# A change to a kernel

A Trainium2 kernel in raw Bass. Each change is traced through the code before it is run; then its result is given, and at the end why.

## The inputs

From the reference program:

~~~python
D_MODEL = 1024
BATCH = 1
SEQ = 256
DEPTH = 2
N_MIXERS = 2
N_POOL_LAYERS = (DEPTH + 1) // 2
N_ATTN_LAYERS = DEPTH // 2
ALPHA = (2.0 * DEPTH) ** 0.25
BETA = (8.0 * DEPTH) ** -0.25
LN_EPS = 1e-5
POOL_WINDOWS = (2, 4, 8, 16)
N_GROUPS = len(POOL_WINDOWS)
GROUP_W = D_MODEL // N_GROUPS
HEAD_DIM = 64
N_HEADS = D_MODEL // (2 * HEAD_DIM)
V_DIM = 2 * HEAD_DIM
D_ATTN = N_HEADS * V_DIM
Q_BLOCK = 128
NUM_BUCKETS = 32
MAX_EXACT = NUM_BUCKETS // 2
MAX_DISTANCE = 128
D_FF = ((int(math.ceil(8 * D_MODEL / 3)) + 255) // 256) * 256
DEPTH_2 = 1
N_HEADS_A = 8
N_HEADS_B = 8
D_A = N_HEADS_A * HEAD_DIM
D_B = N_HEADS_B * HEAD_DIM
N_IDX_HEADS = 8
IDX_DIM = 64
D_RNN = 512
N_RNN_BLOCKS = 8
RNN_BLOCK = D_RNN // N_RNN_BLOCKS
CONV_WIDTH = 4
LRU_C = 8.0
D_FF_2 = 4 * D_MODEL
MOBA_BLOCK = 256
MOBA_TOPK = 3
DSA_MAX_TOPK = 256
N_BUCKETS = 32
N_BRANCHES = 3
N_ATTN_HEADS = N_HEADS_A + N_HEADS_B
EPS = 1e-6
NEG = -1e30
D_IN = sum(IN_SPLITS)
_drawn_inputs = setup_inputs
def setup_inputs(seed=0):
    out = dict(first_inputs(seed))
    for name, value in second_inputs(seed + 1).items():
        if name != "x":
            out[name + "_2"] = value
    return out
def setup_inputs(seed=0):
    import zlib
    import numpy as np
    out = dict(_drawn_inputs(seed))
    spreads = {}
    factors = {'pool_scale': 4.373, 'subln_g': 5.042, 'b_r_2': 8.0, 'b_i_2': 6.576}
    for name, (base, spread) in spreads.items():
        noise = np.random.default_rng([zlib.crc32(name.encode()), seed]).standard_normal(out[name].shape)
        drawn = base * np.exp(spread * noise) if base else spread * noise
        out[name] = __import__('jax').numpy.asarray(drawn.astype(out[name].dtype))
    for name, factor in factors.items():
        out[name] = (out[name] * factor).astype(out[name].dtype)
    return out
~~~

## The kernel

This version passes the check below. Parts that the changes do not touch are left out, as marked.

~~~python
import math
from contextlib import ExitStack
import numpy as np
import concourse.bass as bass
from concourse import mybir
F32 = mybir.dt.float32
F32R = mybir.dt.float32r
ALU = mybir.AluOpType
ACT = mybir.ActivationFunctionType
P = 128
SEQ = 256
NT = SEQ // P
D = 1024
KT = D // P
DFF = 2816
DFF2 = 4096
DEPTH = 2
ALPHA = (2.0 * DEPTH) ** 0.25
LN_EPS = 1e-5
EPS = 1e-6
WINDOWS = (2, 4, 8, 16)
NG = len(WINDOWS)
# ... lines 23 to 25 left out
LAMBDA_INIT = 0.8 - 0.6 * math.exp(-0.3)
NBUCK = 32
MAXD = 128
D_RNN = 512
CT = D_RNN // P
LRU_C = 8.0
# ... lines 32 to 44 left out
SLOTS = 3
# ... lines 46 to 54 left out
U_QI = U_FFN[1] + 3 * NCH
# ... lines 56 to 59 left out
U_XC = U_MOBA + 4
U_DSA = U_XC + 2
U_YC = U_DSA + 4
# ... lines 63 to 66 left out
A_MOBA, A_DSA, A_END = 8, 12, 16
# ... lines 68 to 93 left out
ROWS = {}
# ... lines 95 to 98 left out
    ROWS[_name] = (_row, _n)
# ... lines 100 to 110 left out
def pool_matrices():
    m = np.zeros((P, NG, 384), np.float32)
    for g, w in enumerate(WINDOWS):
# ... lines 114 to 120 left out
def constants():
# ... lines 122 to 124 left out
    return {"c_onehot": one, "c_vecmask": mask, "c_pool": pool_matrices(), "c_causal": causal,
            "c_ident": np.eye(P, dtype=np.float32)}
def build(nc, t, out):
    with ExitStack() as ctx:
        def sb(name, shape, dt=F32):
            return ctx.enter_context(nc.sbuf_tensor(name, shape, dt))
        def sem(name):
            return ctx.enter_context(nc.semaphore(name))
# ... lines 133 to 135 left out
        x = sb("x_rows", [P, NT, D])
        x_hi = sb("x_hi", [P, KT, SEQ], F32R)
        x_lo = sb("x_lo", [P, KT, SEQ], F32R)
        table = sb("table", [P, 16, SEQ])
        gb = sb("gb", [P, 2, D])
# ... lines 141 to 144 left out
        lru_c = sb("lru_c", [P, 2 * CT])
        sp = sb("sp", [P, 4, CT])
        neg_lam = sb("neg_lam", [P, 1])
        e_lam = sb("e_lam", [P, 2])
        sub_gain = sb("sub_gain", [P, 1])
        wi_s = sb("wi_s", [P, NT, IDX_HEADS])
        stats = sb("stats", [P, NT, 2, 6])
        mv = sb("mv", [P, NT, 2])
# ... lines 153 to 162 left out
        def view(at, *dims):
            n = int(np.prod(dims))
            v = arena[:, at:at + n]
            if len(dims) == 2:
                v = v.rearrange("p (a b) -> p a b", a=dims[0])
            if len(dims) == 3:
                v = v.rearrange("p (a b c) -> p a b c", a=dims[0], b=dims[1])
            return v
        ffn_e, ffn_t, ffn_h = view(0, 512), view(512, 512), view(1024, 512)
        h_hi = arena_r[:, 0:512].rearrange("p (a b) -> p a b", a=2)
        h_lo = arena_r[:, 512:1024].rearrange("p (a b) -> p a b", a=2)
        pool_m, pool_w, pool_d = view(0, NG, 384), view(2048, NG, 2, 256), view(4096, KT, SEQ)
# ... lines 175 to 178 left out
        xf, nbuf = view(8192, KT, SEQ), view(10240, NT, D)
        v1, o1 = view(0, NT, D), view(2048, NT, D)
        qk = [view(4096 + 512 * i, 2, SEQ) for i in range(2)]
        logit, prob_e, prob, prob_t = view(5120, 2, 384), view(5888, 2, 384), view(6656, 2, 384), view(7424, 2, 384)
        v_a, v_b = view(0, NT, 512), view(1024, NT, 512)
        qi, ki, dots = view(2048, 4, SEQ), view(3072, SEQ), view(3328, 2, 384)
        score, work, chosen = view(8192, 384), view(8576, 384), view(8960, 384)
        y_hi = arena_r[:, 0:3072].rearrange("p (b k n) -> p b k n", b=3, k=4)
        y_lo = arena_r[:, 3072:6144].rearrange("p (b k n) -> p b k n", b=3, k=4)
        xc, conv, yc, wri = view(9344, CT, 260), view(10384, CT, SEQ), view(11408, CT, SEQ), view(12432, 2, CT, P)
        gr, gi, ra, rt = (view(4096 + 1024 * i, CT, SEQ) for i in range(4))
        rq, gl = view(12432, CT, SEQ), view(8192, CT, SEQ)
        head_scr, sq_scr = view(8192, NT, P), view(8192, NT, D)
        merged, sig, prod = view(0, KT, SEQ), view(2048, 4, SEQ), view(3072, 4, SEQ)
        bank = [ctx.enter_context(nc.psum_tensor(f"bank{i}", [P, 512], F32)) for i in range(8)]
        vec_dram = nc.dram_tensor("bias_vectors", (24, P, 384), F32, kind="Internal").ap()
# ... lines 195 to 197 left out
        unit_done = sem("unit_done")
        gate_read = sem("gate_read")
        up_read = sem("up_read")
        tanh_done = sem("tanh_done")
        h_rounded = sem("h_rounded")
        h_ready = sem("h_ready")
        relu_done = sem("relu_done")
        sq_done = sem("sq_done")
        m_rounded = sem("m_rounded")
        m_ready = sem("m_ready")
        x_in = sem("x_in")
        small_in = sem("small_in")
        pool_in = sem("pool_in")
        vec_out = sem("vec_out")
# ... lines 212 to 218 stand in the diff
        pe_start = sem("pe_start")
        v_start = sem("v_start")
# ... lines 221 to 226 stand in the diff
        s_link = sem("s_link")
        var_ready = sem("var_ready")
        rstd_ready = sem("rstd_ready")
        ss_ready = sem("ss_ready")
        z_ready = sem("z_ready")
        n_ready = sem("n_ready")
        n_turned = sem("n_turned")
# ... lines 234 to 269 left out
        merged_ready = sem("merged_ready")
        merged_rounded = sem("merged_rounded")
        out_ready = sem("out_ready")
        stored = sem("stored")
        block = ctx.enter_context(nc.Block())
        def half(h):
            return slice(h * 512, (h + 1) * 512)
# ... lines 277 to 282 stand in the diff
            return w[k0 * P:(k0 + nk) * P, c0:c0 + nc_].rearrange("(k p) c -> p k c", p=P)
        def load(eng, unit, slot, parts, waits=True):
            if waits:
                eng.wait_ge(lo_done, unit - (SLOTS - 1))
            for dst, src in parts:
                eng.dma_start(dst, src).then_inc(raw_in[slot], 16)
        def halved(slot, src):
            a, b = src.shape[1:]
            dst = raw[slot][:, 0:a * b].rearrange("p (a b) -> p a b", a=a)
            return [(dst[:, h * a // 2:(h + 1) * a // 2, :], src[:, h * a // 2:(h + 1) * a // 2, :]) for h in (0, 1)]
        def load_unit(eng, unit, src):
            load(eng, unit, unit % SLOTS, halved(unit % SLOTS, src), unit >= SLOTS)
        def load_heads(eng, unit, w, q0, k0):
            dst = part(raw, unit % SLOTS, KT)
            load(eng, unit, unit % SLOTS, [(dst[:, :, h * P:(h + 1) * P], by_rows(w, 0, KT, c, P))
                                           for h, c in enumerate((q0, k0))])
        def load_ffn(eng, f):
            u0 = U_FFN[f]
            gate, up, down = t["w_gate"][f], t["w_up"][f], t["w_down"][f]
            load_unit(eng, u0, by_rows(gate, 0, KT, 0, CH))
            load_unit(eng, u0 + 1, by_rows(up, 0, KT, 0, CH))
            first = 1
            if u0 == 0:
                load_unit(eng, 2, by_rows(gate, 0, KT, CH, CH))
                load_unit(eng, 3, by_rows(up, 0, KT, CH, CH))
                load_unit(eng, 4, by_rows(down, 0, 2, 0, D))
# ... lines 309 to 317 left out
            load_unit(eng, u0 + 3 * NCH - 1, by_rows(down, DFF // P - 2, 2, 0, D))
        def load_mlp(eng):
            up, down = t["w_up_2"], t["w_down_2"]
            load_unit(eng, U_MLP, by_rows(up, 0, KT, 0, CH))
# ... lines 322 to 324 left out
                    unit = i * 6 + (U_MLP + 1 + 2 * j)
                    load(eng, unit, slots[2 * j], halved(
                        slots[2 * j], up[:, bass.ds(i * (3 * CH) + (j + 1) * CH, CH)].rearrange(
                            "(k p) c -> p k c", p=P)))
                    load(eng, unit + 1, slots[2 * j + 1], halved(
                        slots[2 * j + 1], down[bass.ds(i * (3 * CH) + j * CH, CH), :].rearrange(
                            "(k p) c -> p k c", p=P)))
# ... lines 332 to 340 stand in the diff
                load_unit(eng, U_V + j, by_rows(w, 2 * j, 2, 2 * D, D))
            for h in range(HEADS):
                load_heads(eng, U_HEAD + h, w, h * VD, D + h * VD)
            for j in range(4):
                load_unit(eng, U_WO + j, by_rows(t["w_o"], 2 * j, 2, 0, D))
            load_ffn(eng, 1)
            w = t["w_in_2"]
            for j in range(2):
                load_unit(eng, U_QI + j, by_rows(w, 0, KT, O_QI + 256 * j, 256))
            load_unit(eng, U_KI, by_rows(w, 0, KT, O_KI, 72))
# ... lines 351 to 356 left out
            for j in range(2):
                load_unit(eng, U_XC + j, by_rows(w, 0, KT, O_XC + 256 * j, 256))
            for j in range(4):
                load_heads(eng, U_DSA + j, w, O_QB + P * j, O_KB + P * j)
            for j in range(2):
                load_unit(eng, U_YC + j, by_rows(w, 0, KT, O_YC + 256 * j, 256))
            for c in range(6):
                half, b = c // 3, c % 3
                for j in range(2):
                    load_unit(eng, U_GATE + 3 * c + j, by_rows(w, 0, KT, O_GT + b * D + half * 512 + j * 256, 256))
                load_unit(eng, U_GATE + 3 * c + 2,
                          by_rows(t[("w_pa_2", "w_pb_2", "w_pc_2")[b]], 0, 4, half * 512, 512))
            for j in range(4):
                load_unit(eng, U_WO2 + j, by_rows(t["w_o_2"], 2 * j, 2, 0, D))
            load_mlp(eng)
            for i in range(NT):
                eng.wait_ge(out_ready, i + 1)
                eng.dma_start(out[i * P:(i + 1) * P, :], x[:, i, :]).then_inc(stored, 16)
            eng.wait_ge(stored, 16 * NT)
            eng.wait_ge(vec_out, 16)
        def mm(*a, **k):
            return nc.tensor.matmul(*a, skip_group_check=True, **k)
        def three(out_, w, w_rest, a, a_rest, start, stop):
# ... lines 380 to 386 stand in the diff
                for k in range(nk):
                    c = slice(j * P, (j + 1) * P)
                    last = three(o, whi[:, k, c], wlo[:, k, c], hi[:, k, :], lo[:, k, :], k == 0, k == nk - 1)
            return last
        def first_project(eng, slot, rounds):
            whi, wlo = (part(w, slot, KT) for w in (w_hi, w_lo))
            for half in range(2):
                eng.wait_ge(x_ready, 2 * rounds + half + 1)
                for j, o in enumerate(two4):
                    for k in range(4 * half, 4 * half + 4):
                        c = slice(j * P, (j + 1) * P)
                        last = three(o, whi[:, k, c], wlo[:, k, c], x_hi[:, k, :], x_lo[:, k, :],
                                     (j, k) == (0, 0), k == KT - 1)
            return last
        def row_phase(eng, unit, rounds):
            for j in range(4):
# ... lines 403 to 406 left out
                if j < 3:
                    last = rows(slot, acc, x_hi, x_lo, 2 * j, 2, D, j == 0, False)
# ... lines 409 to 411 left out
        def rows(slot, banks, hi, lo, k0, nk, width, first, final):
            whi, wlo = (part(w, slot, nk) for w in (w_hi, w_lo))
            for i in range(NT):
                for k in range(nk):
                    a, al = (v[:, k0 + k, i * P:(i + 1) * P] for v in (hi, lo))
                    start, stop = first and k == 0, final and k == nk - 1
                    cols = [slice(n * 512, (n + 1) * 512) for n in range(width // 512)]
                    for n, c in enumerate(cols):
                        mm(banks[i][n], a, whi[:, k, c], start=start, stop=False)
                    for n, c in enumerate(cols):
                        mm(banks[i][n], a, wlo[:, k, c], start=False, stop=False)
                    for n, c in enumerate(cols):
                        last = mm(banks[i][n], al, whi[:, k, c], start=False, stop=stop)
            return last
        def last_rows(slot, hi, lo, k0):
            whi, wlo = (part(w, slot, 2) for w in (w_hi, w_lo))
            for i in range(NT):
                for n in range(2):
                    c, tok = slice(n * 512, (n + 1) * 512), slice(i * P, (i + 1) * P)
                    for k in range(2):
                        last = three(acc[i][n], hi[:, k0 + k, tok], lo[:, k0 + k, tok], whi[:, k, c], wlo[:, k, c],
                                     False, k == 1)
                    if (i, n) != (NT - 1, 1):
                        last.then_inc(rows_done, 1)
            return last
        def quarter_done(eng, phase, units, i, h):
            if (i, h) == (NT - 1, 1):
# ... lines 439 to 441 left out
        acc = [[bank[0][:, :], bank[1][:, :]], [bank[2][:, :], bank[3][:, :]]]
        two4 = [bank[4][:, 0:256], bank[4][:, 256:512]]
        two5 = [bank[5][:, 0:256], bank[5][:, 256:512]]
        def pe_norm(eng, ev, src):
            for i in range(NT):
                for h in range(2):
                    eng.wait_ge(n_ready, 4 * ev + 2 * i + h + 1)
                    for k in range(4):
                        last = nc.tensor.transpose(bank[4 + 2 * i + h][:, k * P:(k + 1) * P],
                                                   src[:, i, (4 * h + k) * P:(4 * h + k + 1) * P], ident[:, :])
                    last.then_inc(n_turned, 1)
        def pe_ffn(eng, f, rounds):
# ... lines 454 to 460 left out
            def down(i, unit, slot, first, final):
# ... lines 462 to 465 left out
                else:
                    last = rows(slot, acc, h_hi, h_lo, 0, 2, D, first, False)
# ... lines 468 to 479 left out
        def pe_mlp(eng):
# ... lines 481 to 484 left out
            def down(i, unit, slot, first, final):
# ... lines 486 to 489 left out
                else:
                    last = rows(slot, acc, h_hi, h_lo, 0, 2, D, first, False)
# ... lines 492 to 515 left out
        def pe_score(eng, a, unit):
# ... lines 517 to 520 left out
            for m in range(2):
                s, r = bank[2 * (a % 2) + m], slice(m * DH, (m + 1) * DH)
                mm(s[:, 0:P], q_k[r, 0, 0:P], q_k[r, 1, 0:P], start=True, stop=True)
                last = mm(s[:, P:384], q_k[r, 0, P:SEQ], q_k[r, 1, 0:SEQ], start=True, stop=True)
            last.then_inc(scored, 1)
        def pe_apply(eng, a):
# ... lines 527 to 532 left out
            if a < A_MOBA:
                h = slice(a * VD, (a + 1) * VD)
                mm(bank[5][:, 0:P], prob_t[:, 0, 0:P], v1[:, 0, h], start=True, stop=True)
                mm(bank[5][:, P:SEQ], prob_t[:, 0, P:SEQ], v1[:, 0, h], start=True, stop=False)
                last = mm(bank[5][:, P:SEQ], prob_t[:, 0, SEQ:384], v1[:, 1, h], start=False, stop=True)
            else:
                v = v_a if a < A_DSA else v_b
                for m in range(2):
                    hd = 2 * ((a - A_MOBA) % 4) + m
                    o, h = bank[5][m * DH:(m + 1) * DH, :], slice(hd * DH, (hd + 1) * DH)
                    mm(o[:, 0:SEQ], v[:, 0, h], prob_t[:, m, 0:SEQ], start=True, stop=False)
                    last = mm(o[:, P:SEQ], v[:, 1, h], prob_t[:, m, SEQ:384], start=False, stop=True)
            last.then_inc(applied, 1)
        def pe_dots(eng, g):
            if g >= 1:
                eng.wait_ge(dots_relu, 2 * g)
            for m in range(2):
                r, s = slice(m * DH, (m + 1) * DH), bank[2 + m]
                mm(s[:, 0:P], qi[r, g, 0:P], ki[r, 0:P], start=True, stop=True)
                last = mm(s[:, P:384], qi[r, g, P:SEQ], ki[r, 0:SEQ], start=True, stop=True)
            last.then_inc(dotted, 1)
        def pe_mixer(eng):
            score_unit = {step_of(u): u for u in range(U_QI, U_GATE)}
            for unit, apply, score_step in TURNS:
# ... lines 557 to 564 left out
                if unit == U_KI:
                    whi, wlo = (part(w, s, KT) for w in (w_hi, w_lo))
                    for k in range(KT):
                        three(bank[4][:, 0:SEQ], whi[:, k, 0:P], wlo[:, k, 0:P], x_hi[:, k, :], x_lo[:, k, :],
                              k == 0, k == KT - 1)
                    for i in range(NT):
                        c, tk = slice(P, P + IDX_HEADS), slice(i * P, (i + 1) * P)
                        for k in range(KT):
                            last = three(bank[4][:, 256 + 8 * i:264 + 8 * i], x_hi[:, k, tk], x_lo[:, k, tk],
                                         whi[:, k, c], wlo[:, k, c], k == 0, k == KT - 1)
# ... lines 575 to 593 left out
        def pe_gates(eng):
            eng.wait_ge(conv_ready, CT)
            eng.wait_ge(wri_in, 64)
            eng.wait_ge(logits_read, A_END)
            for m in range(2):
                for c in range(CT):
                    last = mm(bank[2 * m + c // 2][:, (c % 2) * 256:(c % 2) * 256 + 256], wri[:, m, c, :],
# ... lines 601 to 606 left out
            for c in range(6):
# ... lines 608 to 614 left out
                eng.wait_ge(lo_done, unit + 1)
                if c:
                    eng.wait_ge(p_read, c)
                if c == 2:
                    eng.wait_ge(y_ready, 1)
                b = c % 3
                project(unit % SLOTS, [bank[6 + j // 2][:, (j % 2) * 256:(j % 2) * 256 + 256] for j in range(4)],
# ... lines 622 to 642 stand in the diff
                        last = mm(acc[i][g // 2][:, (g % 2) * 256:(g % 2) * 256 + 256],
                                  pool_d[:, 2 * g + k, i * P:(i + 1) * P], pool_w[:, g, k, :],
                                  start=(k == 0), stop=(k == 1))
# ... lines 646 to 652 stand in the diff
            for j in range(4):
                eng.wait_ge(lo_done, U_V + j + 1)
                if j % 2 == 0:
                    eng.wait_ge(x_ready, 2 + j // 2 + 1)
                rows((U_V + j) % SLOTS, acc, x_hi, x_lo, 2 * j, 2, D, j == 0, j == 3).then_inc(unit_done, 1)
            for unit, apply, score_step in HEAD_TURNS:
                if apply is not None:
# ... lines 660 to 683 left out
        def split_views(slot, indexer):
            if indexer:
                r = raw[slot][:, 0:72 * KT].rearrange("p (k c) -> p k c", k=KT)
                return [[(o[:, :, 0:64], r[:, :, 0:64]), (o[:, :, 64:128], r[:, :, 0:64]),
                         (o[:, :, 128:136], r[:, :, 64:72])] for o in (part(w, slot, KT) for w in (w_hi, w_lo))]
            return [[(w[slot][:, :], raw[slot][:, :])] for w in (w_hi, w_lo)]
        def round_unit(eng, unit, slot, landed, fresh=False, indexer=False):
# ... lines 691 to 693 left out
            for o, i in split_views(slot, indexer)[0]:
                last = nc.scalar.activation(o, i, ACT.Copy)
            last.then_inc(hi_done, 1)
        def rest_unit(eng, unit, slot, indexer=False):
            eng.wait_ge(hi_done, unit + 1)
            his, los = split_views(slot, indexer)
            for (h, _), (o, i) in zip(his, los):
                last = nc.vector.tensor_tensor(o, i, h.bitcast(F32), ALU.subtract)
# ... lines 702 to 705 left out
        def v_split(eng, unit):
            if unit < U_END:
                rest_unit(eng, unit, unit % SLOTS, unit == U_KI)
        def s_norm_split(eng, ev, gain, offset):
            for h in range(2):
                eng.wait_ge(n_turned, 4 * ev + h + 1)
                for k in range(4 * h, 4 * h + 4):
                    more = {"bias": offset(k)} if offset else {}
# ... lines 714 to 716 left out
                for i, landed in enumerate((xf0_ready, xf1_ready)):
                    eng.wait_ge(landed, 2 * ev + h + 1)
                    q = slice(i * P, (i + 1) * P)
                    nc.scalar.activation(x_hi[:, 4 * h:4 * h + 4, q], xf[:, 4 * h:4 * h + 4, q],
                                         ACT.Copy).then_inc(x_rounded, 1)
        hidden_rows = ffn_h.rearrange("p (a b) -> p a b", a=2)
        def s_ffn(eng, f):
# ... lines 724 to 727 left out
            def round_h(i, before):
# ... lines 729 to 731 left out
                nc.scalar.activation(h_hi, hidden_rows, ACT.Copy).then_inc(h_rounded, 1)
# ... lines 733 to 745 left out
        def s_mlp(eng):
# ... lines 747 to 749 left out
            def round_h(i, before):
# ... lines 751 to 753 left out
                nc.scalar.activation(h_hi, hidden_rows, ACT.Copy).then_inc(m_rounded, 1)
# ... lines 755 to 771 left out
        def s_softmax(eng, a):
# ... lines 773 to 775 left out
            for m in range(2):
                for i, c in enumerate((slice(0, P), slice(P, 384))):
                    last = nc.scalar.activation(prob_e[:, m, c], logit[:, m, c], ACT.Exp, scale=-1.0,
                                                bias=nmax[:, m, i:i + 1], accum_out=zsum[:, m, i:i + 1])
# ... lines 780 to 793 left out
        def s_copy_unit(eng, unit):
            eng.wait_ge(unit_done, unit + 1)
            both = bank[4][:, :].rearrange("p (a b) -> p a b", a=2)
            if unit == U_KI:
                nc.scalar.activation(wi_s[:, :, :], bank[4][:, 256:272].rearrange("p (a b) -> p a b", a=2), ACT.Copy)
                nc.scalar.activation(ki, bank[4][:, 0:SEQ], ACT.Copy).then_inc(proj_copied, 1)
                return
            if step_of(unit) is not None:
                dst = qk[step_of(unit) % 2]
            elif unit < U_KI:
                dst = qi[:, 2 * (unit - U_QI):2 * (unit - U_QI) + 2, :]
            elif unit < U_DSA:
                dst = xc[:, 2 * (unit - U_XC):2 * (unit - U_XC) + 2, 3:259]
            else:
                dst = yc[:, 2 * (unit - U_YC):2 * (unit - U_YC) + 2, :]
            nc.scalar.activation(dst, both, ACT.Copy).then_inc(proj_copied, 1)
# ... lines 810 to 815 left out
        def s_mixer(eng):
            for unit, apply, score_step in TURNS:
                if apply is not None:
# ... lines 819 to 821 left out
                    for m in range(2):
                        last = nc.scalar.activation(prob_t[:, m, :], bank[6 + m][:, 0:384], ACT.Copy)
# ... lines 824 to 829 left out
                if unit in (U_VA + 1, U_VB + 1):
                    eng.wait_ge(unit_done, unit + 1)
                    v = v_a if unit < U_VB else v_b
                    for i in range(NT):
                        last = nc.scalar.activation(v[:, i, :], bank[i][:, :], ACT.Copy)
# ... lines 835 to 843 left out
        def s_gates(eng):
            for c in range(6):
                for j in range(3):
                    s_split(eng, U_GATE + 3 * c + j + 2)
                    if (c, j) == (0, 0):
                        eng.wait_ge(ri_ready, 1)
                        for m, o, f, k in ((0, gr, ACT.Exp, -1.0), (1, gi, ACT.Tanh, 0.5)):
                            for n in range(CT):
                                src = bank[2 * m + n // 2][:, (n % 2) * 256:(n % 2) * 256 + 256]
                                last = nc.scalar.activation(o[:, n, :], src, f, scale=k,
                                                            bias=gate_b[:, 4 * m + n:4 * m + n + 1])
# ... lines 855 to 857 left out
                    if (c, j) == (0, 2):
                        eng.wait_ge(ri_sig, 1)
                        for n in range(CT):
                            nc.scalar.activation(rt[:, n, :], gr[:, n, :], ACT.Tanh, scale=lru_c[:, n:n + 1])
                            nc.scalar.activation(ra[:, n, :], gr[:, n, :], ACT.Exp, scale=lru_c[:, n:n + 1])
                            last = nc.scalar.activation(rq[:, n, :], gr[:, n, :], ACT.Exp,
                                                        scale=lru_c[:, CT + n:CT + n + 1])
# ... lines 865 to 870 left out
                    if (c, j) == (2, 0):
                        eng.wait_ge(yc_ready, 1)
                        nc.scalar.activation(y_hi[:, 2], yc, ACT.Copy).then_inc(yc_rounded, 1)
# ... lines 874 to 884 left out
        def s_rms(eng, n):
            for i in range(NT):
                for h in range(2):
                    eng.wait_ge(z_ready, 4 * n + 2 * i + h + 1)
                    c = slice(h * 512, (h + 1) * 512)
# ... lines 890 to 892 left out
        def _(eng):
            for name, (row, n) in ROWS.items():
                eng.dma_start(prow[row:row + n, :], t[name]).then_inc(small_in, 16)
            for dst, src in ((onehot, t["c_onehot"]), (vecmask, t["c_vecmask"]), (ident[:, :], t["c_ident"]),
                             (causal[:, :], t["c_causal"]), (tab[:, 0:8], t["rel_table"]),
                             (tab[:, 8:24], t["rel_bias_2"])):
# ... lines 899 to 917 stand in the diff
            for j in range(4):
                s_split(eng, U_V + j + 2)
            eng.wait_ge(unit_done, U_V + 4)
            for i in range(NT):
                for h in range(2):
                    last = nc.scalar.activation(v1[:, i, h * 512:(h + 1) * 512], acc[i][h], ACT.Copy)
# ... lines 924 to 936 left out
            s_norm_split(eng, 3, lambda k: col("ln_mix_g", 8 + k), lambda k: col("ln_mix_b", 8 + k))
# ... lines 938 to 955 left out
        V = nc.vector
        TILE_COLS = (slice(0, P), slice(P, 384))
        TABLE_COLS = (slice(P, SEQ), slice(0, SEQ))
        var_count = [0]
        def variance(out_cols, src, factor, eps):
            V.tensor_scalar(vareps[:, out_cols], src, factor, eps, ALU.mult, ALU.add).then_inc(var_ready, 1)
            var_count[0] += 1
            return var_count[0]
        def v_layernorm(eng, link, residual, centred=None):
            n = []
            for i in range(NT):
                for h in range(2):
                    residual(i, h)
                    ins = V.bn_stats(stats[:, i, h, :], x[:, i, half(h)])
                link(ins)
                link(V.bn_aggr(mv[:, i, :], stats[:, i, :, :]))
                n.append(variance(slice(i, i + 1), mv[:, i, 1:2], 1.0, LN_EPS))
                if centred and i == 0:
                    centred(i)
            for i in range(NT):
# ... lines 976 to 979 left out
        def v_transposed(eng, ev, gain, offset):
            for h in range(2):
                eng.wait_ge(n_turned, 4 * ev + 2 + h + 1)
                for k in range(4 * h, 4 * h + 4):
                    src = bank[6 + h][:, (k % 4) * P:(k % 4 + 1) * P]
                    if offset:
                        last = V.tensor_scalar(xf[:, k, P:SEQ], src, gain(k), offset(k), ALU.mult, ALU.add)
                    else:
                        last = V.tensor_scalar(xf[:, k, P:SEQ], src, gain(k), None, ALU.mult)
                last.then_inc(xf1_ready, 1)
                ks = slice(4 * h, 4 * h + 4)
                for i in range(NT):
                    q = slice(i * P, (i + 1) * P)
                    eng.wait_ge(x_rounded, 4 * ev + 2 * h + i + 1)
                    last = V.tensor_tensor(x_lo[:, ks, q], xf[:, ks, q], x_hi[:, ks, q].bitcast(F32), ALU.subtract)
                last.then_inc(x_ready, 1)
        def v_merged_low(eng, h):
            eng.wait_ge(merged_rounded, h + 1)
            k = slice(4 * h, 4 * h + 4)
            V.scalar_tensor_tensor(x_lo[:, k, :], merged[:, k, :], 0.5, x_hi[:, k, :].bitcast(F32),
                                   ALU.mult, ALU.subtract).then_inc(x_ready, 1)
        def v_residual(eng, phase, units, i, h, factor):
            quarter_done(eng, phase, units, i, h)
            c = half(h)
            return V.scalar_tensor_tensor(x[:, i, c], x[:, i, c], factor, acc[i][h], ALU.mult, ALU.add)
        def v_ln_phase(eng, link, ev, phase, unit, nat, g, b, layer):
            eng.wait_ge(nat_ready, nat)
            for i in v_layernorm(eng, link, lambda i, h: link(v_residual(eng, phase, unit + 1, i, h, ALPHA))):
                v_normalise(i)
            v_transposed(eng, ev, lambda k: col(g, 8 * layer + k), lambda k: col(b, 8 * layer + k))
        def v_normalise(i):
            for h in range(2):
                V.tensor_scalar(x[:, i, half(h)], x[:, i, half(h)], mv[:, i, 0:1], rstd[:, i:i + 1],
                                ALU.subtract, ALU.mult).then_inc(n_ready, 1)
        def v_rms(eng, link, n_rms):
            n = []
            for i in range(NT):
                eng.wait_ge(ss_ready, 4 * n_rms + 2 * i + 2)
                link(V.tensor_tensor(sumsq[:, i, 2:3], sumsq[:, i, 0:1], sumsq[:, i, 1:2], ALU.add))
                n.append(variance(slice(i, i + 1), sumsq[:, i, 2:3], 1.0 / D, EPS))
            for i in range(NT):
# ... lines 1021 to 1027 left out
        def v_ffn(eng, f):
            u0 = U_FFN[f]
            def silu(i):
                eng.wait_ge(tanh_done, i + (f * NCH + 1))
                V.scalar_tensor_tensor(ffn_t, ffn_e, 1.0, bank[4][:, :], ALU.add, ALU.mult).then_inc(gate_read, 1)
# ... lines 1033 to 1036 left out
            def low(i):
                eng.wait_ge(h_rounded, i + (f * NCH + 1))
                V.tensor_tensor(h_lo, ffn_h.rearrange("p (a b) -> p a b", a=2), h_hi.bitcast(F32),
                                ALU.subtract).then_inc(h_ready, 1)
# ... lines 1041 to 1055 left out
        def v_mlp(eng):
# ... lines 1057 to 1061 left out
            def low(i):
                eng.wait_ge(m_rounded, i + 1)
                V.tensor_tensor(h_lo, ffn_h.rearrange("p (a b) -> p a b", a=2), h_hi.bitcast(F32),
                                ALU.subtract).then_inc(m_ready, 1)
# ... lines 1066 to 1081 left out
        def v_logits(eng, link, a):
# ... lines 1083 to 1089 left out
            for m in range(2):
                slot = a if a < A_MOBA else 8 + 2 * (a - A_MOBA) + m if a < A_DSA else 2 * (a - A_DSA) + m
                for i in range(NT):
                    c = TILE_COLS[i]
                    src = logit[:, m, c] if a >= A_DSA else bank[2 * (a % 2) + m][:, c]
# ... lines 1095 to 1113 left out
        def v_out_step(eng, a):
# ... lines 1115 to 1118 left out
            else:
                b, pr = (a - A_MOBA) // 4, (a - A_MOBA) % 4
                eng.wait_ge(o_squared, a + 1)
                V.tensor_tensor(y_lo[:, b, pr, :], bank[5][:, 0:SEQ], y_hi[:, b, pr, :].bitcast(F32),
                                ALU.subtract).then_inc(o_copied, 1)
        def v_dots(eng, link, g):
# ... lines 1125 to 1134 left out
            if g == 3:
                for i, c in enumerate(TILE_COLS):
                    last = V.scalar_tensor_tensor(work[:, c], score[:, c], IDX_SCALE, causal[:, TABLE_COLS[i]],
                                                  ALU.mult, ALU.add)
                link(last)
        def v_topk_round(eng, link):
            for i, c in enumerate(TILE_COLS):
                last = V.max(top8[:, i, :], work[:, c])
            link(last)
            for i, c in enumerate(TILE_COLS):
                last = V.match_replace(work[:, c], top8[:, i, :], work[:, c], TAKEN)
            link(last)
        def v_conv(eng, link, n):
# ... lines 1148 to 1150 left out
            link(V.tensor_scalar(o, xc[:, n, 3:259], col("conv_w_2", 12 + n), col("conv_b_2", n), ALU.mult, ALU.add))
            for tap in (2, 1, 0):
                ins = V.scalar_tensor_tensor(o, xc[:, n, tap:tap + 256], col("conv_w_2", 4 * tap + n), o,
                                             ALU.mult, ALU.add)
# ... lines 1155 to 1157 left out
        def v_mixer(eng, link):
            for unit, apply, score_step in TURNS:
# ... lines 1160 to 1163 left out
                v_split(eng, unit + 2)
# ... lines 1165 to 1172 left out
                if U_DSA <= unit < U_DSA + CT:
# ... lines 1174 to 1176 left out
        def v_gates(eng, link):
            for c in range(6):
                half, b = c // 3, c % 3
                for j in range(3):
                    v_split(eng, U_GATE + 3 * c + j + 2)
                    if (c, j) == (0, 1):
                        eng.wait_ge(ri_act, 1)
                        link(V.tensor_scalar(gr, gr, 1.0, None, ALU.add))
                        V.reciprocal(gr, gr).then_inc(ri_sig, 1)
                        eng.wait_ge(gelu_sq, 1)
                        link(V.tensor_scalar(gl, gl, GELU_A, 1.0, ALU.mult, ALU.add))
                        V.tensor_tensor(gl, gl, yc, ALU.mult).then_inc(gelu_z, 1)
                    if (c, j) == (1, 0):
                        eng.wait_ge(lru_act, 1)
                        link(V.scalar_tensor_tensor(rt, rq, 1.0, rt, ALU.add, ALU.mult))
                        V.tensor_scalar(rt, rt, -4.0 * ROOT_MIN, None, ALU.min).then_inc(lru_u2, 1)
                        eng.wait_ge(ri_act, 2)
                        link(V.scalar_tensor_tensor(gi, gi, 1.0, conv, ALU.add, ALU.mult))
                    if (c, j) == (1, 1):
                        eng.wait_ge(gelu_t, 1)
                        link(V.scalar_tensor_tensor(yc, gl, 1.0, yc, ALU.add, ALU.mult))
                    if (c, j) == (1, 2):
                        eng.wait_ge(lru_root, 1)
                        link(V.tensor_tensor(rt, rt, gi, ALU.mult))
                        for n in range(CT):
                            last = V.tensor_tensor_scan(gr[:, n, :], ra[:, n, :], rt[:, n, :], 0.0, ALU.mult, ALU.add)
                        link(last)
                        V.scalar_tensor_tensor(yc, yc, 0.5, gr, ALU.mult, ALU.mult).then_inc(yc_ready, 1)
                    if (c, j) == (2, 0):
                        eng.wait_ge(yc_rounded, 1)
                        V.tensor_tensor(y_lo[:, 2], yc, y_hi[:, 2].bitcast(F32), ALU.subtract).then_inc(y_ready, 1)
                    if (c, j) == (5, 2):
                        v_merged_low(eng, 0)
                    if j == 2:
                        eng.wait_ge(unit_done, U_GATE + 3 * c + 3)
                        m = merged[:, 4 * half:4 * half + 4, :]
                        o = m if b == 0 else prod
                        eng.wait_ge(gate_act, 2 * c + 2)
                        for n in range(2):
                            last = V.scalar_tensor_tensor(
                                o[:, 2 * n:2 * n + 2, :], sig[:, 2 * n:2 * n + 2, :], 1.0,
                                bank[6 + n][:, :].rearrange("p (a b) -> p a b", a=2), ALU.add, ALU.mult)
                        last.then_inc(p_read, 1)
                        eng.wait_ge(p_read, c + 1)
                        if b:
                            ins = V.tensor_tensor(m, m, prod, ALU.add)
# ... lines 1223 to 1227 left out
        def _(eng):
            link = Link(eng, v_link)
            eng.wait_ge(small_in, SMALL)
# ... lines 1231 to 1233 left out
            eng.wait_ge(v_start, 2)
            lam = par[:, ROWS["lru_lambda_2"][0]:ROWS["lru_lambda_2"][0] + CT]
            link(V.tensor_scalar(sp[:, 0, :], lam, -1.0, None, ALU.mult))
            V.tensor_tensor(sp[:, 1, :], sp[:, 0, :], lam, ALU.max).then_inc(v_start, 1)
            eng.wait_ge(pe_start, 2)
            V.scalar_tensor_tensor(vec, bank[5][0:24, 0:384], 1.0 / SM, vecmask, ALU.mult, ALU.add).then_inc(v_start, 1)
            b0 = ROWS["b_r_2"][0]
# ... lines 1241 to 1270 stand in the diff
                    eng.wait_ge(turned, apply + 1)
                    if apply:
                        eng.wait_ge(applied, apply)
                    V.tensor_copy(prob_t[:, 0, :], bank[6][:, 0:384]).then_inc(pt_copied, 1)
                if score_step is not None:
                    v_logits(eng, link, score_step)
                if unit is not None:
                    v_split(eng, unit + 2)
# ... lines 1279 to 1283 left out
            n = variance(slice(0, 16), sumsq[:, :, :].rearrange("p a b -> p (a b)"), 1.0 / VD, LN_EPS)
            eng.wait_ge(rstd_ready, n)
            eng.wait_ge(o_copied, HEADS)
            for i in range(NT):
                for h in range(2):
                    o = o1[:, i, half(h)].rearrange("p (h v) -> p h v", h=4)
# ... lines 1290 to 1293 left out
            for j in range(4):
                v_split(eng, U_WO + j + 2)
            v_ln_phase(eng, link, 3, 1, U_FFN[1] - 1, 2, "ln_mix_g", "ln_mix_b", 1)
            v_ffn(eng, 1)
            eng.wait_ge(nat_ready, 3)
            eng.wait_ge(gb_in, 16 * 9)
            def centred(i):
                link(V.scalar_tensor_tensor(x[:, i, :], x[:, i, :], mv[:, i, 0:1], gb[:, 0, :],
                                            ALU.subtract, ALU.mult))
            for i in v_layernorm(eng, link, lambda i, h: link(v_residual(eng, 2, U_QI, i, h, ALPHA)), centred):
                for h in range(2):
                    V.scalar_tensor_tensor(x[:, i, half(h)], x[:, i, half(h)], rstd[:, i:i + 1], gb[:, 1, half(h)],
                                           ALU.mult, ALU.add).then_inc(z_ready, 1)
# ... lines 1307 to 1311 left out
            for j in range(4):
                v_split(eng, U_WO2 + j + 2)
            for i in range(NT):
# ... lines 1315 to 1319 left out
            for i in range(NT):
                for h in range(2):
                    v_residual(eng, 4, U_END, i, h, 1.0).then_inc(z_ready, 1)
            eng.wait_ge(gb_in, 16 * 10)
            for i in v_rms(eng, link, 2):
                V.scalar_tensor_tensor(x[:, i, :], x[:, i, :], rstd[:, i:i + 1], gb[:, 0, :], ALU.mult,
                                       ALU.mult).then_inc(out_ready, 1)
        @block.gpsimd
        def _(eng):
            G = nc.gpsimd
            def load_gb(*names_layers):
                for r, (name, k) in enumerate(names_layers):
                    src = t[name].rearrange("a b -> (a b)")[k * D:(k + 1) * D]
                    eng.dma_start(gb[:, r, :], src.partition_broadcast(P)).then_inc(gb_in, 16)
            def roots(n, cols, done=[0]):
                for _ in range(n):
                    at = slice(done[1], done[1] + cols) if n > 1 else slice(0, cols)
# ... lines 1337 to 1342 left out
            def ln_roots():
                done[1] = 0
                roots(NT, 1, done)
            def natural(ev, loaded):
                eng.wait_ge(n_turned, 4 * ev + 4)
                eng.wait_ge(gb_in, loaded)
                for i in range(NT):
                    last = G.tensor_tensor(x[:, i, :], x[:, i, :], gb[:, 0, :], ALU.mult)
                last.then_inc(nat_link, 1)
                nat[0] += 1
                eng.wait_ge(nat_link, 2 * nat[0] - 1)
                for i in range(NT):
                    last = G.tensor_tensor(x[:, i, :], x[:, i, :], gb[:, 1, :], ALU.add)
                last.then_inc(nat_link, 1)
                eng.wait_ge(nat_link, 2 * nat[0])
                eng.sem_inc(nat_ready, 1)
            nat = [0]
# ... lines 1360 to 1365 stand in the diff
            def toeplitz(slot, head, n=8):
                src = bass.AP(vec_dram.tensor, vec_dram.offset + head * P * 384 + 127,
                              [[383, P], [P * 384, n], [1, SEQ]])
# ... lines 1369 to 1376 stand in the diff
            for m, name in enumerate(("w_r_2", "w_i_2")):
# ... lines 1378 to 1386 stand in the diff
            eng.wait_ge(logits_read, HEADS)
            toeplitz(0, 16).then_inc(table2_in, 16)
            roots(1, 16, done)
            ln_roots()
            natural(3, 112)
            load_gb(("ln_ffn_g", 1), ("ln_ffn_b", 1))
            ln_roots()
            ln_roots()
            load_gb(("final_norm_g_2", 0))
            eng.wait_ge(x_ready, 10)
            G.memset(xc[:, :, 0:3], 0.0).then_inc(set_done, 1)
            ln_roots()
            ln_roots()
def kernel(**inputs):
# ... lines 1401 to 1407 left out
    for k in ("x", "pool_w", "w_qkv", "w_o", "lam_p", "w_in_2", "w_r_2", "w_i_2", "w_pa_2", "w_pb_2", "w_pc_2",
# ... lines 1409 to 1411 left out
    for k in ROWS:
# ... lines 1413 to 1420 left out
    out = nc.dram_tensor("out", (SEQ, D), F32, kind="ExternalOutput").ap()
    build(nc, rows_of, out)
    r = run_bass_kernel_spmd(nc, [arrays], core_ids=[0])
    return r.results[0]["out"].reshape(1, SEQ, D)
~~~

## The check

Each version is built for the chip and then run in the instruction-level simulator with its race detector on. The run must end, and the outputs must be finite and agree with the reference within bounds. A version can fail by a data race, a semaphore race, a deadlock, NaN or inf, wrong values, a read of memory that it has not written, or a refusal by the build. The simulator fills memory that was never written with NaN and refuses most reads of bytes that still belong to an earlier tile. The race detector takes semaphore waits and drains, with what follows from them, as order. Queue order serves between TensorE's matmuls and transposes, except in the row-tile case below; on another engine it does not order a compute instruction's write after an earlier compute instruction's read, whatever the distance. It also counts as data races, when nothing orders them, two engines on one PSUM bank and 32-partition quadrant, reads included; two matmuls from different row tiles of one tiling mode into one bank and quadrant; and two Pool instructions in which different Q7 cores both read or both write the same 16 partitions, the cores being counted from each operand's start partition. A wait on an engine's compute instruction covers its earlier compute instructions. Most reads of SBUF or PSUM bytes last written under another tensor's name are refused, padding included.

## Change 1, to the kernel above

~~~diff
--- before.py
+++ after.py
@@ -212,7 +212,6 @@
         table_in = sem("table_in")
         table2_in = sem("table2_in")
         gb_in = sem("gb_in")
-        gb_used = sem("gb_used")
         wri_in = sem("wri_in")
         set_done = sem("set_done")
         wri_zero = sem("wri_zero")
@@ -221,6 +220,7 @@
         s_start = sem("s_start")
         pooled = sem("pooled")
         pool_copied = sem("pool_copied")
+        pool_scaled = sem("pool_scaled")
         mixed = sem("mixed")
         rows_done = sem("rows_done")
         v_link = sem("v_link")
@@ -277,6 +277,7 @@
         def col(name, k=0):
             at = ROWS[name][0] + k
             return par[:, at:at + 1]
+        SMALL = 16 * (len(ROWS) + 7)
         def part(tile, slot, a):
             return tile[slot][:, :].rearrange("p (a b) -> p a b", a=a)
         def by_rows(w, k0, nk, c0, nc_):
@@ -332,9 +333,11 @@
             load_unit(eng, U_END - 1, by_rows(down, DFF2 // P - 2, 2, 0, D))
         @block.sync
         def _(eng):
-            eng.dma_start(x[:, :, :], t["x"].rearrange("(i p) d -> p i d", p=P)).then_inc(x_in, 16)
             eng.dma_start(pool_m, t["c_pool"]).then_inc(pool_in, 16)
+            for i in range(NT):
+                eng.dma_start(x[:, i, :], t["x"][i * P:(i + 1) * P, :]).then_inc(x_in, 16)
             eng.dma_start(pool_w, t["pool_w"].rearrange("g (k p) d -> p g k d", p=P)).then_inc(pool_in, 16)
+            eng.wait_ge(small_in, SMALL)
             load_ffn(eng, 0)
             w = t["w_qkv"]
             for j in range(4):
@@ -380,7 +383,6 @@
             mm(out_, w, a, start=start, stop=False)
             mm(out_, w, a_rest, start=False, stop=False)
             return mm(out_, w_rest, a, start=False, stop=stop)
-        SMALL = 16 * (len(ROWS) + 7)
         def project(slot, outs, hi, lo, nk=KT):
             whi, wlo = (part(w, slot, nk) for w in (w_hi, w_lo))
             for j, o in enumerate(outs):
@@ -622,21 +624,23 @@
                         y_hi[:, b], y_lo[:, b], nk=4).then_inc(unit_done, 1)
         @block.tensor
         def _(eng):
+            eng.wait_ge(pool_in, 16)
+            for i, (src, dst) in enumerate(((slice(0, 256), 0), (slice(256, 384), 128))):
+                eng.wait_ge(x_in, 16 * (i + 1))
+                for k in range(KT):
+                    b, o, g = bank[k // 2], (k % 2) * 256, k // 2
+                    last = mm(b[:, o + dst:o + 256], x[:, i, k * P:(k + 1) * P], pool_m[:, g, src],
+                              start=(i == 0 and k % 2 == 0), stop=(i == 1))
+                    if i and k % 2:
+                        last.then_inc(pooled, 1)
             eng.wait_ge(small_in, SMALL)
             nc.tensor.transpose(bank[4][:, 0:NROWS], prow, ident[0:NROWS, 0:NROWS]).then_inc(pe_start, 1)
             mm(bank[5][0:24, 0:384], tab, onehot, start=True, stop=True).then_inc(pe_start, 1)
             eng.wait_ge(set_done, 2)
             eng.wait_ge(v_start, 1)
             mm(bank[6][:, 0:2], ones, lprod, start=True, stop=True).then_inc(pe_start, 1)
-            eng.wait_ge(x_in, 16)
-            eng.wait_ge(pool_in, 32)
-            for k in range(KT):
-                b, o, g = bank[k // 2], (k % 2) * 256, k // 2
-                mm(b[:, o:o + 256], x[:, 0, k * P:(k + 1) * P], pool_m[:, g, 0:256], start=True, stop=False)
-                last = mm(b[:, o + 128:o + 256], x[:, 1, k * P:(k + 1) * P], pool_m[:, g, 256:384],
-                          start=False, stop=True)
-            last.then_inc(pooled, 1)
-            eng.wait_ge(pool_copied, 1)
+            eng.wait_ge(pool_scaled, 1)
+            eng.wait_ge(pool_copied, NG)
             for i in range(NT):
                 for g in range(NG):
                     for k in range(2):
@@ -646,7 +650,7 @@
                     if g % 2:
                         last.then_inc(mixed, 1)
             eng.wait_ge(v_start, 4)
-            eng.wait_ge(s_start, 2)
+            eng.wait_ge(s_start, 1)
             pe_norm(eng, 0, x)
             pe_ffn(eng, 0, 0)
             pe_norm(eng, 1, x)
@@ -899,19 +903,18 @@
                 eng.dma_start(dst, src).then_inc(small_in, 16)
             with nc.allow_non_contiguous_dma("256 numbers"):
                 eng.dma_start(lp, t["lam_p"].rearrange("a b -> b a")).then_inc(small_in, 16)
+            for g in range(NG):
+                eng.wait_ge(pooled, g + 1)
+                nc.scalar.activation(pool_d[:, 2 * g:2 * g + 2, :], bank[g][:, :].rearrange("p (a b) -> p a b", a=2),
+                                     ACT.Copy).then_inc(pool_copied, 1)
             s_split(eng, 0)
             eng.wait_ge(v_start, 3)
             nc.scalar.activation(sp[:, 2, :], sp[:, 1, :], ACT.Exp, scale=-1.0).then_inc(s_link, 1)
-            eng.wait_ge(s_link, 1)
-            nc.scalar.activation(sp[:, 3, :], sp[:, 2, :], ACT.Ln, bias=1.0).then_inc(s_start, 1)
             eng.wait_ge(pe_start, 3)
             nc.scalar.activation(e_lam[:, :], bank[6][:, 0:2], ACT.Exp).then_inc(s_start, 1)
             s_split(eng, 1)
-            eng.wait_ge(pooled, 1)
-            for h in range(4):
-                last = nc.scalar.activation(pool_d[:, 2 * h:2 * h + 2, :],
-                                            bank[h][:, :].rearrange("p (a b) -> p a b", a=2), ACT.Copy)
-            last.then_inc(pool_copied, 1)
+            eng.wait_ge(s_link, 1)
+            nc.scalar.activation(sp[:, 3, :], sp[:, 2, :], ACT.Ln, bias=1.0).then_inc(s_start, 1)
             s_norm_split(eng, 0, lambda k: col("ln_mix_g", k), lambda k: col("ln_mix_b", k))
             s_ffn(eng, 0)
             s_norm_split(eng, 1, lambda k: col("ln_ffn_g", k), lambda k: col("ln_ffn_b", k))
@@ -1241,30 +1244,31 @@
             for m, k in ((0, -1.0), (1, 0.5)):
                 V.tensor_scalar(gate_b[:, 4 * m:4 * m + 4], par[:, b0 + 4 * m:b0 + 4 * m + 4], k, None, ALU.mult)
             V.tensor_scalar(sub_gain[:, :], col("subln_g"), 1.0 - LAMBDA_INIT, None, ALU.mult)
-            eng.wait_ge(s_start, 1)
-            link(V.scalar_tensor_tensor(sp[:, 0, :], sp[:, 0, :], 0.0, sp[:, 3, :], ALU.max, ALU.add))
+            eng.wait_ge(gb_in, 16)
+            eng.wait_ge(pool_in, 32)
             for k in range(2):
-                V.tensor_scalar(lru_c[:, k * CT:(k + 1) * CT], sp[:, 0, :], -LRU_C * (k + 1), None, ALU.mult)
-            eng.wait_ge(s_start, 2)
-            link(V.tensor_tensor(neg_lam[:, :], e_lam[:, 1:2], e_lam[:, 0:1], ALU.subtract))
-            link(V.tensor_scalar(neg_lam[:, :], neg_lam[:, :], LAMBDA_INIT, None, ALU.subtract))
+                last = V.tensor_tensor(pool_w[:, :, k, :], pool_w[:, :, k, :],
+                                       gb[:, 0, :].rearrange("p (g d) -> p g d", g=NG), ALU.mult)
+            last.then_inc(pool_scaled, 1)
             v_split(eng, 0)
-            v_split(eng, 1)
-            eng.wait_ge(gb_in, 16)
-            tmp = view(10240, NT, D)
             def pool_residual(i, h):
                 eng.wait_ge(mixed, 2 * i + h + 1)
-                V.tensor_tensor(tmp[:, i, half(h)], acc[i][h], gb[:, 0, half(h)], ALU.mult).then_inc(gb_used, 1)
-                eng.wait_ge(gb_used, 2 * i + h + 1)
-                link(V.scalar_tensor_tensor(x[:, i, half(h)], x[:, i, half(h)], ALPHA, tmp[:, i, half(h)],
+                link(V.scalar_tensor_tensor(x[:, i, half(h)], x[:, i, half(h)], ALPHA, acc[i][h],
                                             ALU.mult, ALU.add))
             for i in v_layernorm(eng, link, pool_residual):
                 v_normalise(i)
             v_transposed(eng, 0, lambda k: col("ln_mix_g", k), lambda k: col("ln_mix_b", k))
+            v_split(eng, 1)
             v_ffn(eng, 0)
             v_ln_phase(eng, link, 1, 0, U_V - 1, 1, "ln_ffn_g", "ln_ffn_b", 0)
             for j in range(4):
                 v_split(eng, U_V + j + 2)
+            eng.wait_ge(s_start, 2)
+            link(V.scalar_tensor_tensor(sp[:, 0, :], sp[:, 0, :], 0.0, sp[:, 3, :], ALU.max, ALU.add))
+            for k in range(2):
+                V.tensor_scalar(lru_c[:, k * CT:(k + 1) * CT], sp[:, 0, :], -LRU_C * (k + 1), None, ALU.mult)
+            link(V.tensor_tensor(neg_lam[:, :], e_lam[:, 1:2], e_lam[:, 0:1], ALU.subtract))
+            link(V.tensor_scalar(neg_lam[:, :], neg_lam[:, :], LAMBDA_INIT, None, ALU.subtract))
             eng.wait_ge(table_in, 32)
             for unit, apply, score_step in HEAD_TURNS:
                 if apply is not None:
@@ -1360,6 +1364,11 @@
             G.memset(ones, 1.0).then_inc(set_done, 1)
             G.memset(minus_half[:, :], -0.5).then_inc(set_done, 1)
             load_gb(("pool_scale", 0))
+            eng.wait_ge(pool_scaled, 1)
+            load_gb(("ln_mix_g", 0), ("ln_mix_b", 0))
+            ln_roots()
+            natural(0, 48)
+            load_gb(("ln_ffn_g", 0), ("ln_ffn_b", 0))
             eng.wait_ge(v_start, 4)
             eng.dma_start(vec_dram, vec.unsqueeze(1).broadcast_to([24, P, 384])).then_inc(vec_out, 16)
             eng.wait_ge(vec_out, 16)
@@ -1369,8 +1378,6 @@
                 return eng.dma_start(table[:, slot:slot + n, :], src)
             toeplitz(0, 0).then_inc(table_in, 16)
             toeplitz(8, 8).then_inc(table_in, 16)
-            eng.wait_ge(gb_used, 4)
-            load_gb(("ln_mix_g", 0), ("ln_mix_b", 0))
             eng.wait_ge(pe_start, 3)
             G.memset(wri, 0.0).then_inc(wri_zero, 1)
             eng.wait_ge(wri_zero, 1)
@@ -1378,9 +1385,6 @@
                 for e in range(2):
                     r = slice(e * DH, (e + 1) * DH)
                     eng.dma_start(wri[r, m, :, r], t[name][e:8:2].rearrange("n c d -> c n d")).then_inc(wri_in, 16)
-            ln_roots()
-            natural(0, 48)
-            load_gb(("ln_ffn_g", 0), ("ln_ffn_b", 0))
             ln_roots()
             natural(1, 80)
             load_gb(("ln_mix_g", 1), ("ln_mix_b", 1))
~~~

### Trace

Step 1. The hunks in order.
- Semaphore `gb_used` goes and `pool_scaled` comes in.
- `SMALL` moves up, ahead of the sync block.
- Sync: `pool_m` is loaded first, then `x` as two DMAs on `x_in`, then `pool_w` on `pool_in`, then a wait on `small_in`.
- PE: pool matmuls into banks 0-3 move to the front, run over `i` and then `k`, with `pooled` counted per bank. Waits on `pool_scaled` and `pool_copied` >= 4 follow. `s_start` is awaited at 1.
- ACT: four copies to `pool_d` move to the front, the `e_lam` Exp precedes the Ln, and the Ln moves later.
- DVE: `pool_w` is scaled by `gb`, `tmp` goes, and `v_split(1)` and the `sp`/`neg_lam` chain move later.
- Pool: the gb loads and `natural(0, 48)` move ahead of the `vec_dram` store, the toeplitz loads and `wri`.

Step 2. Names. `SMALL` uses `len(ROWS)`, a module value, and is now set before the sync block that uses it. In the printed code every use of `gb_used` is removed: the increment and wait in `pool_residual`, and the Pool wait at 4. Lines left out cannot be checked for another. `pool_scaled` has one increment, on the second DVE multiply (`k`=1), and two waits at 1, on PE and Pool. That balances.

Step 3. PSUM bits in the pool matmuls. At i=0, k=0: bank 0, columns 0:256, start=True clears the bank and writes. At k=1: columns 256:512, start=False; those bits were just cleared, so the write overwrites. At i=0, k=6 and 7 the same holds in bank 3. At i=1, k=0: columns 128:256 with `pool_m[:, g, 256:384]`, width 128 on both sides, bits set, so it accumulates. At i=1, k=7: bank 3, columns 384:512, accumulates. No later start falls into an open group. The sums equal the old ones.

Step 4. Does ACT read a bank that PE still writes? `last.then_inc(pooled, 1)` fires at i=1 for k=1, 3, 5, 7, thus after the last write to banks 0, 1, 2, 3 in turn. ACT waits `pooled, g + 1` and reads bank g. While it reads bank 0, PE is in bank 1 or above. PE then uses banks 4, 5, 6, and returns to banks 0-3 only after `eng.wait_ge(pool_copied, NG)`, all four copies. This closes with that wait.

Step 5. What does the first PE wait prove? `eng.wait_ge(pool_in, 16)` is meant to mean that `pool_m` has landed. The increments of `pool_in` are two: `eng.dma_start(pool_m, t["c_pool"]).then_inc(pool_in, 16)` and, three DMAs later on the same queue, `pool_w ... .then_inc(pool_in, 16)`. Sync has no wait between them; its first wait, on `small_in`, stands after both. So both can be in flight at once, 32 in total against a threshold of 16.

The Trainium skill's DMA page, on why a semaphore rises by 16, says each participating engine posts its own +1 and that two DMAs in flight on one semaphore can fill each other's count; completion is not FIFO per issuing engine. For example, 15 engines done with `pool_m` and one engine done with `pool_w` would need that one engine to have finished `pool_m` too if its ring and ordered writes hold; but an engine ahead can count 2 while another counts 0: 8 engines at 2 and 8 engines at 0 give 16 with half of `pool_m` missing. The wait can therefore be met by different increments. The old code waited `pool_in, 32`, the full total, which had no such case. The suspicion stands.

Step 6. The same question for `x_in`. For i=0 and i=1 sync issues two DMAs, each +16, with no wait between them. PE waits `16 * (i + 1)`: 16 at i=0, 32 at i=1. At 32 all is in. At 16 either DMA's increments may fill the count, so `x[:, 0, 0:128]` may be read while rows are still arriving. A second instance of the same fault. Nothing else on PE before these matmuls orders them; the `small_in` wait stands after them, and it counts ACT's loads anyway.

Step 7. Are the other shared DMA semaphores staged the same way? `small_in` is awaited at its total; `table_in` at 32 after two loads; `wri_in` at 64 after four. `gb_in`: 16 for `pool_scale`, and the next pair is issued only after `pool_scaled`, which follows DVE's `gb_in` >= 16; then 48 covers all three, and 80 follows `natural(0, 48)`. These waits each cover everything then issued. Only the two new ones do not.

Step 8. Scaling. `pool_w[:, :, k, :]` is [128, 4, 256] and `gb[:, 0, :]` viewed as (g d) is also [128, 4, 256]; both are fp32 in SBUF, legal on DVE. The output column g*256+d receives scale g*256+d, so `acc` equals the old `acc * gb`. DVE waits `gb_in` 16 and `pool_in` 32, the full total here, before writing. PE reads `pool_w` after `pool_scaled`. Pool overwrites `gb` after `pool_scaled` too, and that wait covers both multiplies. Sound.

Step 9. Order and deadlock. Pool waits `pool_scaled`, whose DVE predecessors need only `small_in`, `v_start`, `v_link`, `pe_start`, `gb_in` and `pool_in`. `pe_start` comes after the pool matmuls, which need only loads. ACT blocks on `pooled` before `s_split(0)`; PE reaches `pooled` without ACT compute, since the pool matmuls need only sync's loads. `v_split(1)` needs `hi_done` 2, given by ACT before `s_norm_split(0)`. `natural(0, 48)` needs `n_turned` 4, which needs `rstd` from the preceding `ln_roots`. There is no cycle in the printed code.

Step 10. `s_start`: the first increment is now the `e_lam` Exp, so PE's wait at 1 guards bank 6 before `pe_norm` writes it. DVE waits 2 before using `sp[:, 3, :]` and `e_lam`. Both increments are ACT's, in queue order. `s_link` is awaited before the Ln reads `sp[:, 2, :]`. Closed by those waits.

Step 11. The `vec` store now runs after `natural(0, 48)`. The place of `vec` is in lines left out, so whether `xf` or FFN writes touch its bytes cannot be told and carries no weight. The table consumers still wait `table_in, 32`.

Step 12. Weighing. Arithmetic, banks and other waits hold. The forecast rests on `eng.wait_ge(pool_in, 16)`, met first by PE, with `x_in` at 16 next: each threshold can be reached by increments of two unordered DMAs. That is a semaphore race, and it would show as a data race on `pool_m` only behind it. The doubt is whether the detector takes DMAs of one queue as ordered; the skill page gives no such order.

Verdict before the run: it fails with a semaphore race (chance of passing: 23 in 100).

### Result

The version failed with a semaphore race.

~~~text
SemaphoreRace: PE (I-444) waits for semaphore $117 pool_in >= 16, which can be met by SP (I-52) (incremented it to 16) and also by SP (I-55) (incremented it to 32): on hardware the wait may pass after either.
~~~

## Trying a fix

Step 5 found this fault: PE's `pool_in >= 16` (I-444) can be met by SP's I-52, the `pool_m` load, or I-55, the `pool_w` load. Step 6 gives `x_in` the same slip. Each load awaited alone needs its own semaphore; a total of 32 would drop the staging.

~~~diff
--- before.py
+++ after.py
@@ -207,6 +207,8 @@
         m_ready = sem("m_ready")
         x_in = sem("x_in")
+        x_in_1 = sem("x_in_1")
         small_in = sem("small_in")
         pool_in = sem("pool_in")
+        pool_w_in = sem("pool_w_in")
         vec_out = sem("vec_out")
         table_in = sem("table_in")
@@ -336,6 +338,6 @@
             eng.dma_start(pool_m, t["c_pool"]).then_inc(pool_in, 16)
             for i in range(NT):
-                eng.dma_start(x[:, i, :], t["x"][i * P:(i + 1) * P, :]).then_inc(x_in, 16)
-            eng.dma_start(pool_w, t["pool_w"].rearrange("g (k p) d -> p g k d", p=P)).then_inc(pool_in, 16)
+                eng.dma_start(x[:, i, :], t["x"][i * P:(i + 1) * P, :]).then_inc((x_in, x_in_1)[i], 16)
+            eng.dma_start(pool_w, t["pool_w"].rearrange("g (k p) d -> p g k d", p=P)).then_inc(pool_w_in, 16)
             eng.wait_ge(small_in, SMALL)
             load_ffn(eng, 0)
@@ -627,5 +629,5 @@
             eng.wait_ge(pool_in, 16)
             for i, (src, dst) in enumerate(((slice(0, 256), 0), (slice(256, 384), 128))):
-                eng.wait_ge(x_in, 16 * (i + 1))
+                eng.wait_ge((x_in, x_in_1)[i], 16)
                 for k in range(KT):
                     b, o, g = bank[k // 2], (k % 2) * 256, k // 2
@@ -1246,5 +1248,5 @@
             V.tensor_scalar(sub_gain[:, :], col("subln_g"), 1.0 - LAMBDA_INIT, None, ALU.mult)
             eng.wait_ge(gb_in, 16)
-            eng.wait_ge(pool_in, 32)
+            eng.wait_ge(pool_w_in, 16)
             for k in range(2):
                 last = V.tensor_tensor(pool_w[:, :, k, :], pool_w[:, :, k, :],
~~~

Each of the four loads now has a semaphore that rises only to 16, so every wait names one load. DVE touches only `pool_w`, so its wait needs `pool_w_in` alone; PE reaches `pool_w` through `pool_scaled`. Two more semaphores are taken, and a left-out wait for 32 on `pool_in` would hang, which is unlikely. The larger risk is the later `vec` store, whose bytes the printed lines do not place. Chance of passing: 80 in 100.

The patched version passed the check.

The run confirms the patch as a whole on the simulator (the patched version was not run on a chip). It cures the fault: each wait at 16 is now the full count of one load, and the staged start stays. No run tested the `x_in_1` hunks alone. The forecast's worry about a `pool_in` wait for 32 in left-out lines was a guess; the pass shows no hang. It gives up two semaphores and no overlap. A semaphore for each load is not the only cure, as the try had it: sync could also wait for one load before it issues the next on the same semaphore, which would give up their overlap.

## Why change 1 failed

The rule that decides the case is from the Trainium skill's DMA page: the engines that serve a DMA finish independently and post their own +1, so two DMAs in flight on one semaphore can fill each other's count. Before the change `pool_in` was awaited at 32, its full total, and `x_in` at 16 with a single `x` load. By the skill page a chip could be harmed too, with matmuls reading stale `pool_m` (not run).

The trace in hindsight. The forecast was right, and by the real cause. Step 5 decided it. Step 6 named a second instance, `x_in` at 16 with two loads in flight; the message does not report it, and the patched version removes it with `x_in_1`, which no run tested alone. The doubt in step 12, whether the detector orders DMAs of one queue, is settled for this pair: it does not. Step 11, on where `vec` lies, and the search for other uses of `gb_used` in step 2 rested on left-out lines; the patched version leaves both unchanged and passes.

To carry over. When a change splits a load, or lowers a wait from a semaphore's full total to a part of it, check that every DMA on that semaphore which the wait does not count is ordered after the wait, or after the completion of the DMAs that it counts; issue order on one queue does not make a partial count name the first DMA.
